# A change to a kernel

A Trainium2 kernel in raw Bass. Each change is traced through the code before it is run; then its result is given, and at the end why.

## The inputs

From the reference program:

~~~python
D_MODEL = 1024
BATCH = 1
SEQ = 1024
DEPTH = 1
DEC_BATCH = 8
DEC_SEQ = 8
PAST_LEN = 4096
PAGE_SIZE = 128
HEAD_DIM = 64
MIX_WIDTH = D_MODEL
RWKV_WIDTH = MIX_WIDTH // 2
ATTN_WIDTH = MIX_WIDTH - RWKV_WIDTH
RWKV_HEADS = RWKV_WIDTH // HEAD_DIM
ATTN_HEADS = ATTN_WIDTH // HEAD_DIM
DECAY_LORA = 32
AAA_LORA = 32
GATE_LORA = 96
RWKV_PROJ = 3 * RWKV_WIDTH + DECAY_LORA + AAA_LORA + GATE_LORA
IN_PROJ = RWKV_PROJ + 3 * ATTN_WIDTH
DILATED = ((128, 1), (512, 4), (2048, 16))
WIN_MAX = 2048
ROPE_THETA = 10000.0
N_GROUPS = 4
EXPERTS_PER_GROUP = 8
N_EXPERTS = N_GROUPS * EXPERTS_PER_GROUP
TOP_K_INNER = 2
EXPERT_FF = 256
PLE_DIM = 256
RMS_EPS = 1e-6
LNX_EPS = 1e-5 * HEAD_DIM
NEG_INF = -1e30
kernel_name = 'hymba_rwkv7_dilated_hmoe_step'
~~~

The reference program's inputs, by name, type and shape:

~~~text
x_prompt: float32 [1, 1024, 1024]
x_sample: float32 [8, 8, 1024]
cache_k_win: float32 [1, 8, 2048, 8, 64]
cache_v_win: float32 [1, 8, 2048, 8, 64]
state_wkv: float32 [1, 8, 8, 64, 64]
state_shift: float32 [1, 8, 1696]
p_prompt: float32 [1, 1, 1024, 256]
p_sample: float32 [1, 8, 8, 256]
norm_mix: float32 [1, 1024]
w_in: float32 [1, 1024, 3232]
mu_shift: float32 [1, 1696]
decay_w0: float32 [1, 512]
decay_w2: float32 [1, 32, 512]
iclr_a0: float32 [1, 512]
iclr_a2: float32 [1, 32, 512]
gate_g2: float32 [1, 96, 512]
k_k: float32 [1, 512]
k_a: float32 [1, 512]
r_k: float32 [1, 8, 64]
lnx_w: float32 [1, 512]
lnx_b: float32 [1, 512]
attn_out_norm: float32 [1, 512]
w_out: float32 [1, 1024, 1024]
norm_ffn: float32 [1, 1024]
router_group_w: float32 [1, 1024, 4]
router_group_b: float32 [1, 4]
router_expert_w: float32 [1, 1024, 32]
router_expert_b: float32 [1, 32]
expert_w_gate: float32 [1, 32, 1024, 256]
expert_w_up: float32 [1, 32, 1024, 256]
expert_w_down: float32 [1, 32, 256, 1024]
norm_ple: float32 [1, 1024]
ple_gate_w: float32 [1, 1024, 1024]
ple_proj: float32 [1, 256, 1024]
norm_final: float32 [1024]
~~~

## The kernel

This version passes the check below. Parts that the changes do not touch are left out, as marked.

~~~python
import numpy as np
import concourse.bass as bass
from concourse import mybir
from contextlib import ExitStack
D = 1024
KD = D // 128
S = 1024
NB, NT = 8, 8
TS = NB * NT
T = S + TS
CW = 64
NC = S // CW
NCH = NC + 1
# ... lines 14 to 19 left out
TT = 9
CHUNKS = [(0, 352), (352, 352), (704, 384)]
LOGC = float(np.exp(np.float64(-0.5)))
# ... lines 23 to 29 left out
PC = {}
# ... lines 31 to 36 left out
PCN = _at
def dyn(ap, i):
    return ap[:, bass.ds(i, 1)]
def shift_out(act, bank, n, raw, out, rest):
    a, w = CHUNKS[n]
    prompt = min(w, S - a)
    act.activation(out[:, a:a + w], bank[:, 0:w], ACT.Copy, scale=rest)
    return raw_out(act, bank, n, raw)
def shift_in(dve, raw, edge, ends, ends_ready, out, mu):
    rp, rs = raw[:, 0:S + 1], raw[:, S + 1:].rearrange("p (b t) -> p b t", b=NB)
    os_ = out[:, S:T].rearrange("p (b t) -> p b t", b=NB)
    dve.tensor_copy(rs[:, :, 0:1], edge.unsqueeze(2))
    dve.tensor_copy(ends.unsqueeze(2), rs[:, :, NT:NT + 1]).then_inc(ends_ready, 1)
    dve.scalar_tensor_tensor(out=out[:, 0:S], in0=rp[:, 0:S], scalar=mu, in1=out[:, 0:S], op0=ALU.mult, op1=ALU.add)
    dve.drain()
    return dve.scalar_tensor_tensor(out=os_, in0=rs[:, :, 0:NT], scalar=mu, in1=os_, op0=ALU.mult, op1=ALU.add)
def raw_out(act, bank, n, raw, rows=128):
# ... lines 54 to 60 left out
def inputs(nc, g):
    with ExitStack() as ctx:
        sb = lambda n, s: ctx.enter_context(nc.sbuf_tensor(n, s, f32))
        sem = g.sems["inputs"].__getitem__
        bank = g.bank
# ... lines 66 to 71 left out
        rows = (128, 32)
        x_in = [sem(f"x{i}") for i in range(6)]
        squared, summed, stripped, spread, meaned, rooted, normed, w_in, done, evac, tail, tail_evac, first, mixed, mixed_b, params = (
            sem(n) for n in NAMES["inputs"][6:])
        with nc.Block() as block:
# ... lines 77 to 118 left out
                def out(n):
                    act.wait_ge(done, n + 1)
                    raw_out(act, bank[3 + n], n, raw[0]).then_inc(evac, 1)
# ... lines 122 to 145 left out
            def _(pe):
# ... lines 147 to 159 left out
                def lora(n, ks):
                    a, w = CHUNKS[n]
                    for k in ks:
                        pe.wait_ge(normed, KD * n + k + 1)
                        mm = pe.matmul(bank[3 + n][:, 0:w], wl[:, k, 0:128], g.uT[:, k, a:a + w], start=(k == 0), stop=(k == KD - 1))
                        if k == KD - 1:
                            mm.then_inc(done, 1)
                def keys(n, ks):
                    a, w = CHUNKS[n]
                    for k in ks:
                        mm = pe.matmul(bank[n][:, 0:w], g.w3[:, 128 * (KD + k):128 * (KD + k) + 128], g.uT[:, k, a:a + w], start=(k == 0), stop=(k == KD - 1))
                        if k == KD - 1:
                            mm.then_inc(g.sems["early"]["k_mm"], 1)
# ... lines 173 to 243 left out
def rwkv(nc, g):
    with ExitStack() as ctx:
        sb = lambda n, s: ctx.enter_context(nc.sbuf_tensor(n, s, f32))
# ... lines 247 to 253 left out
        k, kk, v, tmp, lw, icl = (g.mixed[:, a:a + T] for a in range(3 * T, 9 * T, T))
        cum, cumb = sb("cum", [128, T]), sb("cumb", [128, T])
        bon = [sb(f"bon{i}", [128, T]) for i in range(2)]
        ar, bk = sb("ar", [128, NCH, 2, CW]), sb("bk", [128, NCH, 2, CW])
# ... lines 258 to 269 left out
        chunk_gain, seq_gain = sb("chunk_gain", [128, 2, NC]), sb("seq_gain", [128, 2, NB])
        bank = g.bank
        flat = lambda x: x.rearrange("p c t -> p (c t)")
        c3 = lambda x: x.rearrange("p (c t) -> p c t", c=NCH)
        gain, gain_before, gain_inv = cum, cumb, lw
# ... lines 275 to 280 left out
        key_rows, key_spread = flat(bv[:, :, :])[0:2 * TT, 0:128], tmp
        SPANS = ((0, 512), (512, 512), (1024, T - 1024))
        PARTS3 = ((0, 320), (320, 384), (704, 384))
# ... lines 284 to 304 left out
        at = {z: x for x, z in enumerate(SLOTS)}
# ... lines 306 to 310 left out
        CENTER, NORM_SPREAD, KEY_SPREAD = (7, 2, 3), (7, 2, 3), (2, 3, 7)
        center_bank = lambda j, n: bank[(7, 1, 0)[n] if j == J - 1 else CENTER[n]]
        param = lambda name, j: g.prm[:, PC[name] + j:PC[name] + j + 1]
        before = lambda j: j - 1 if j >= 1 else None
        after = lambda j: j + 1 if j + 1 < J else None
        def jobs(j):
            found = []
            if after(j) is not None:
                found += [(q, 0, j + 1) for q in "wa"]
                if j >= 0:
                    found += [("k", 0, j + 1)]
# ... lines 322 to 328 stand in the diff
                found += [("g", n, j - 1) for n in range(3)]
            if j == J - 1:
                found += [("q", 2, None)] + [("h", n, None) for n in range(3)]
# ... lines 332 to 338 stand in the diff
        def wait_made(engine, j, x):
            engine.wait_ge(s["b_slot"], NS * j + x + 1)
        def wait_read(engine, j, x):
            engine.wait_ge(free[x % 2], USES * j + x // 2 + 1)
        with nc.Block() as block:
            @block.sync
            def _(sp):
                def load_w3(q, j):
                    sp.dma_start(w3[:, KIND[q], :, :], g.d_wrkv[j, KIND[q]]).then_inc(s["w3_" + q], 16)
                def load_wwa(j):
                    sp.dma_start(wwa[j % 2][:, :], g.d_w2a2[:, 128 * j:128 * j + 128]).then_inc(wwa_in[j % 2], 16)
# ... lines 350 to 353 left out
                def spread_rows(rows, out, made, n, stored, landed):
                    sp.wait_ge(s[made], n)
                    sp.dma_start(g.rows[:, :, :].rearrange("h a t -> (h a) t"), rows).then_inc(s[stored], 16)
# ... lines 357 to 362 left out
                def next_w3(q, j):
                    if j + 1 < J:
                        sp.wait_ge(s[q + "_mm"], 3 * j + 3)
# ... lines 366 to 371 left out
                for j in range(-1, J + 1):
                    jn, jp = after(j), before(j)
                    if j == J:
                        sp.wait_ge(s["a_rkr"], J)
# ... lines 376 to 379 left out
                        sp.wait_ge(s["c_sev"], (NC + 1) * (J - 1) + NB + 4)
                    if jp is not None:
                        sp.wait_ge(s["c_sev"], (NC + 1) * (jp + 1))
                        sp.dma_start(g.o_pwkv[128 * jp:128 * jp + 128, :], st[:, NC % 2, :]).then_inc(g.c_outs, 16)
# ... lines 384 to 404 left out
                    if jn == J - 1:
                        for q in "rkv":
                            sp.wait_ge(s[q + "_mm"], 3 * J)
# ... lines 408 to 415 left out
            def _(pe):
                def head_sums(of, out):
                    for tt in range(TT):
                        n = rows_of(tt)
                        mm = pe.matmul(out[0:n, 2 * tt:2 * tt + 2], of[:, 128 * tt:128 * tt + n], g.headsel[:, :], start=True, stop=True)
                    return mm
                def sums_in_rows(of, out):
                    order = (0, TT - 1) + tuple(range(1, TT - 1))
                    for tt in order:
                        n = rows_of(tt)
                        mm = pe.matmul(out[0:2 * TT, 0:n], strip[:, TT - 1 - tt:3 * TT - 1 - tt], of[:, 128 * tt:128 * tt + n],
                                       start=(tt == order[0]), stop=(tt == order[-1]))
                    return mm
                def spread(of, out, part):
                    for tt in range(4 * part, min(4 * part + 4, TT)):
                        n = rows_of(tt)
                        for h in range(2):
                            mm = pe.matmul(out[E * h:E * h + E, 128 * (tt % 4):128 * (tt % 4) + n],
                                           of[0:n, 2 * tt + h:2 * tt + h + 1].broadcast_to([n, E]), g.ident[0:n, 0:n], start=True, stop=True)
                    return mm
                def project(q, n, p, out, rows):
                    a, w = CHUNKS[n]
                    for kd in rows:
                        mm = pe.matmul(out[:, 0:w], w3[:, KIND[q], kd, :], g.uT[:, kd, a:a + w], start=(kd == 0), stop=(kd == KD - 1))
                    if rows[-1] == KD - 1:
                        mm.then_inc(s[q + "_mm"], 1)
                def job(j, q, n, rows=range(KD)):
                    todo = jobs(j)
                    i = [z[:2] for z in todo].index((q, n))
                    p = todo[i][2]
                    a, w = CHUNKS[n]
                    out = bank[4 + i % 3]
                    if rows[0] == 0 and i >= 3:
                        qb, nb, pb = todo[i - 3]
                        if pb is None:
                            pe.wait_ge(s["t_ev"], nb + 1)
                        else:
                            pe.wait_ge(s[qb + "_ev"], 3 * pb + nb + 1)
                    elif rows[0] == 0 and j == J:
                        pe.wait_ge(s["t_ev"], 6)
                    if q in "wa":
                        at_ = slice(0, 32) if q == "w" else slice(32, 64)
                        pe.matmul(out[:, 0:w], wwa[p % 2][at_, :], g.tw[at_, a:a + w], start=True, stop=True).then_inc(s[q + "_mm"], 1)
                    elif q == "g":
                        if n == 0:
                            pe.wait_ge(wg_in[p % 2], 16 * (p // 2 + 1))
                        pe.matmul(out[:, 0:w], wg2[p % 2][:, :], g.sg[:, a:a + w], start=True, stop=True).then_inc(s["g_mm"], 1)
                    else:
                        if n == 0 and rows[0] == 0:
                            pe.wait_ge(s["w3_" + q], 16 * (p + 1))
                        project(q, n, p, out, rows)
# ... lines 467 to 485 left out
                def slot(j, x):
# ... lines 487 to 515 left out
                    elif z[0] == "start":
                        pe.wait_ge(s0_in[j % 2], 16 * (j // 2 + 1))
                        pe.wait_ge(s["a_ar1"], j + 1)
# ... lines 519 to 526 left out
                    elif z[0] == "bonus":
                        a, w = CHUNKS[z[1]]
                        pe.wait_ge(s["a_rkr"], j + 1)
                        mm = pe.matmul(out[:, 0:w], g.headones[:, :], tmp[:, a:a + w], start=True, stop=True)
                    elif z[0] == "gm":
                        pe.wait_ge(s["a_bk"], j + 1)
# ... lines 533 to 553 left out
                    else:
# ... lines 555 to 557 left out
                        for c in range(c0, c0 + m):
                            for hh in range(2):
                                o = (c - c0) * CW
                                if z[0] == "turned":
                                    mm = pe.matmul(out[hs(hh), o:o + CW], ar[hs(hh), c, 0, :], g.ident[hs(hh), hs(hh)], start=True, stop=True)
                                else:
                                    mm = pe.matmul(out[hs(hh), o:o + CW], wt[hs(hh), c, :], xa[j % 2][hs(hh), xs(hh, c), :], start=True, stop=True)
                    mm.then_inc(s["b_slot"], made)
                halves = (range(0, 4), range(4, 8))
                def first_jobs(j):
                    jn = after(j)
# ... lines 569 to 574 stand in the diff
                    def group(n):
                        if 0 <= j < J:
                            slot(j, 2 * n)
# ... lines 578 to 581 left out
                            attention_part(2 * KD + n - 10)
                    if 0 <= j < J:
# ... lines 584 to 593 stand in the diff
                            job(j, "a", n)
                        group(n)
# ... lines 596 to 602 stand in the diff
                            pe.wait_ge(s["d_sq"], 3 * jp + 3)
                            pe.wait_ge(s["d_in"], jp + 1)
                            (sums_in_rows if own and ahead else head_sums)(squares, bank[3]).then_inc(s["d_var"], 1)
                    if behind and not ahead:
                        pe.wait_ge(s["d_rec"], jp + 1)
                        for part in range(3):
                            spread(stat, bank[NORM_SPREAD[part]], part).then_inc(s["d_bc"], 1)
                    for n in range(6):
                        if ahead:
                            job(j, "r", n // 2, halves[n % 2])
                        if behind and n == 1:
                            for i in range(3):
                                job(j, "g", i)
# ... lines 616 to 626 stand in the diff
                        group(15 + n)
                    group(19)
                def products_am(j):
                    pe.wait_ge(s["a_k"], j + 1)
                    pe.wait_ge(s["r_ev"], 3 * j + 3)
# ... lines 632 to 667 left out
                def step_u(j, c):
# ... lines 669 to 671 left out
                    if c < NC:
                        pe.wait_ge(s["c_sev"], (NC + 1) * j + c + 1)
# ... lines 674 to 681 left out
                    if c == NC:
                        pe.wait_ge(s["c_sev"], (NC + 1) * (j + 1))
# ... lines 684 to 705 left out
                def inverse_and_steps(j):
# ... lines 707 to 722 left out
                    pe.wait_ge(s["a_query"], jp + 1)
# ... lines 724 to 753 left out
                    pe.wait_ge(s["c_um"], jp + 1)
                    pe.wait_ge(s["c_yev"], 2 * (jp + 1))
# ... lines 756 to 763 stand in the diff
            @block.scalar
            def _(act):
                def shift_out(j, q, n, b):
                    a, w = CHUNKS[n]
                    prompt = min(w, S - a)
                    col = J * KIND[q] + j
                    act.wait_ge(s[q + "_mm"], 3 * j + n + 1)
                    act.activation(OUT[q][:, a:a + w], b[:, 0:w], ACT.Copy, scale=rest[:, col:col + 1])
                    end = act.activation(RAW[q][:, 1 + a:1 + a + prompt], b[:, 0:prompt], ACT.Copy)
                    if prompt < w:
                        rs = RAW[q][:, S + 1:].rearrange("p (b t) -> p b t", b=NB)
                        end = act.activation(rs[:, :, 1:NT + 1], b[:, prompt:w].rearrange("p (b t) -> p b t", b=NB), ACT.Copy)
                    end.then_inc(s[q + "_ev"], 1)
                def attention_out(m):
                    i, n = m // 3, m % 3
# ... lines 779 to 793 stand in the diff
                        x = at[z]
                        b = bank[x % 2]
# ... lines 796 to 809 left out
                        else:
# ... lines 811 to 813 left out
                            end = act.activation((bv if z[0] == "bv" else wt)[:, c0:c0 + m, :], b[:, 0:m * CW].rearrange("p (c x) -> p c x", c=m), ACT.Copy)
                        end.then_inc(free[x % 2], 1)
                    def query_out():
                        act.wait_ge(s["a_ar1"], j + 1)
                        act.activation(query[:, :, :], ar[:, :, 1, :], ACT.Copy).then_inc(s["a_query"], 1)
# ... lines 819 to 825 stand in the diff
                        act.wait_ge(s["a_v"], jn)
# ... lines 827 to 834 stand in the diff
                        side(("turn",))
                    if j == J - 1:
                        act.wait_ge(s["a_rkr"], J)
                        attention_out(0)
                    if behind:
                        if jp:
                            act.wait_ge(g.rw_out, 16 * jp)
                        for n, (a, w) in enumerate(CHUNKS):
# ... lines 843 to 852 left out
                    if ahead:
                        act.wait_ge(s["a_cum"], jn + 1)
                        act.activation(gain_before[:, :], cumb[:, :], ACT.Exp, scale=-LOGC)
                        out("k", 1)
                    if behind:
                        act.wait_ge(s["d_eps"], jp + 1)
                        rows = norm_rows if ahead else stat[:, :]
                        act.activation(rows, rows, ACT.Sqrt).then_inc(s["d_root"], 1)
# ... lines 861 to 863 left out
                    if ahead:
# ... lines 865 to 867 left out
                        act.activation(gain[:, :], cum[:, :], ACT.Exp, scale=-LOGC).then_inc(s["a_exp"], 1)
                        act.wait_ge(s["a_kk"], jn + 1)
                        if behind:
                            act.wait_ge(s["n_stored"], 16 * (jp + 1))
                        act.activation(tmp[:, :], kk[:, :], ACT.Square).then_inc(s["a_sq"], 1)
# ... lines 873 to 876 left out
                    if own:
                        side(("bk", 2))
# ... lines 879 to 886 stand in the diff
                        out("r", 1)
                    if own:
                        side(("bk", 3))
# ... lines 890 to 892 left out
                    if own:
                        side(("turned", 2))
# ... lines 895 to 903 stand in the diff
                            act.wait_ge(s["d_bcx"], jp + 1)
                        if ahead:
# ... lines 906 to 927 left out
                def steps(j):
# ... lines 929 to 934 left out
                    for c in range(NCH):
                        act.wait_ge(s["c_u"], NCH * j + c + 1)
                        act.activation(uv[0:64, c, :, :], g.banks[0:64, 0:2, 0:E], ACT.Copy).then_inc(s["c_uev"], 1)
                        if c < NC:
                            act.activation(faded[:, :], st[:, c % 2, :], ACT.Copy, scale=chunk_gain[:, j % 2, c:c + 1]).then_inc(s["c_faded"], 1)
                        parts(1)
                        if c < NC and c % 8 == 7:
                            act.wait_ge(s["c_y"], NCH * j + c + 1)
                            act.activation(yT[:, (c - 7) * CW:(c + 1) * CW], bank[3][:, :], ACT.Copy).then_inc(s["c_yev"], 1)
                        if j == J - 1 and c in (4, 9):
                            attention_out(3 + c // 9)
                        parts(1)
                    act.wait_ge(s["c_y"], NCH * (j + 1))
# ... lines 948 to 955 stand in the diff
                    else:
                        for h in range(PARTS):
                            inverse_turned(0, h)
                    between(j)
            @block.vector
            def _(dve):
                def br(m, n):
                    return m.unsqueeze(1).broadcast_to([128, n, m.shape[-1]])
                def b3(b, m):
                    return b[:, 0:m * CW].rearrange("p (c t) -> p c t", c=m)
                def shift_in(j, q, part):
                    a, w = PARTS3[part]
                    w = min(w, S - a)
                    raw, out, mu = RAW[q], OUT[q], param(MU[q], j)
                    dve.wait_ge(s[q + "_ev"], 3 * j + part + 1)
                    if part == 2:
                        rs = raw[:, S + 1:].rearrange("p (b t) -> p b t", b=NB)
                        dve.tensor_copy(rs[:, :, 0:1], g.edges[:, J * KIND[q] + j, :].unsqueeze(2))
                        dve.tensor_copy(g.ends[:, J * KIND[q] + j, :], raw[:, S::NT + 1]).then_inc(s["ends"], 1)
                    end = dve.scalar_tensor_tensor(out=out[:, a:a + w], in0=raw[:, a:a + w], scalar=mu, in1=out[:, a:a + w], op0=ALU.mult, op1=ALU.add)
                    if part == 2:
                        dve.drain()
                        os_ = out[:, S:T].rearrange("p (b t) -> p b t", b=NB)
                        end = dve.scalar_tensor_tensor(out=os_, in0=rs[:, :, 0:NT], scalar=mu, in1=os_, op0=ALU.mult, op1=ALU.add)
                    return end
                def scan(j, n):
# ... lines 982 to 993 stand in the diff
                    dve.drain()
# ... lines 995 to 1001 stand in the diff
                    def pairs(q):
                        x = at[("gm", q)]
                        c0, c1 = 4 * q, min(4 * q + 4, NCH)
                        wait_made(dve, j, x)
                        for hh in range(2):
                            dve.tensor_tensor(gm[:, c0:c1, hh, :], bank[hh][:, 0:128 * (c1 - c0)].rearrange("p (c x) -> p c x", c=c1 - c0),
                                              br(g.m_pair[:, 0 if c1 <= NC else 1, :], c1 - c0), ALU.mult).then_inc(free[hh], 1)
# ... lines 1009 to 1018 left out
                    if own:
# ... lines 1020 to 1028 left out
                        if ahead:
                            scan(jn, 0)
                        for n, (a, w) in enumerate(CHUNKS):
# ... lines 1032 to 1039 stand in the diff
                    if own:
                        pairs(0)
                    if ahead:
                        decay(jn)
                        keys(jn, 0)
                    if own:
# ... lines 1046 to 1056 left out
                    if behind:
                        dve.wait_ge(s["d_root"], jp + 1)
                        rows = norm_rows if ahead else stat[:, :]
                        dve.reciprocal(rows, rows).then_inc(s["d_rec"], 1)
# ... lines 1061 to 1076 left out
                    if behind:
                        dve.drain()
                        dve.scalar_tensor_tensor(out=cen, in0=cen, scalar=param("lnx_b", jp), in1=bon[jp % 2][:, :], op0=ALU.add, op1=ALU.add)
                    if behind:
                        dve.drain()
                        for n, (a, w) in enumerate(CHUNKS):
                            dve.wait_ge(s["g_mm"], 3 * jp + n + 1)
# ... lines 1084 to 1116 stand in the diff
                        shift_in(jn, "r", 2)
# ... lines 1118 to 1138 stand in the diff
                    for sub in range(2):
                        dve.wait_ge(s["b_am"], 2 * j + sub + 1)
# ... lines 1141 to 1159 left out
                def inverse_and_steps(j):
# ... lines 1161 to 1170 left out
                    if j < J:
                        first_parts(j)
                        shift_in(j, "v", 2).then_inc(s["a_v"], 1)
# ... lines 1174 to 1177 left out
                    for c in range(NCH):
                        parts(1)
                        if c < NC:
                            dve.wait_ge(s["c_s"], (NC + 1) * jp + c + 1)
                            dve.wait_ge(s["c_faded"], NC * jp + c + 1)
# ... lines 1183 to 1192 left out
                    dve.wait_ge(s["c_s"], (NC + 1) * (jp + 1))
                    dve.tensor_tensor(sn[:, :, :], bank[3][:, :].rearrange("p (b e) -> p b e", b=NB), s0[jp % 2][:, :, :], ALU.add)
                    dve.drain()
                    dve.tensor_tensor(sn[:, :, :], sn[:, :, :], seq_gain[:, jp % 2, :].unsqueeze(2).broadcast_to([128, NB, E]), ALU.mult).then_inc(s["d_in"], 1)
# ... lines 1197 to 1201 left out
                for h in range(2):
                    dve.memset(strip[hs(h), TT * (h + 1) - 1:TT * (h + 1)], 1.0)
# ... lines 1204 to 1210 stand in the diff
SCALE = E ** -0.5
NSEL = 1280
KB = NSEL // 128
def attention(nc, g):
    with ExitStack() as ctx:
        sb = lambda n, s: ctx.enter_context(nc.sbuf_tensor(n, s, f32))
        bank = g.bank
# ... lines 1218 to 1256 left out
        at = {}
# ... lines 1258 to 1265 left out
        with nc.Block() as block:
# ... lines 1267 to 1311 left out
            def _(pe):
                def project(j):
                    if j:
                        pe.wait_ge(s["q_w"], 16 * j)
                    else:
                        pe.wait_ge(g.qkv_in, 16)
                    for i in range(2 if j else 0):
                        for n, (a, w) in enumerate(CHUNKS):
                            if i and n:
                                pe.wait_ge(free[n - 1], uses(n - 1) * j)
                            for k in range(KD):
                                mm = pe.matmul(bank[QK[i][n]][:, 0:w], w3[:, k, i, :], g.uT[:, k, a:a + w], start=(k == 0), stop=(k == KD - 1))
                            mm.then_inc(s["q_mm"], 1)
                    if j:
                        pe.wait_ge(s["s_oev"], 2 * j)
                    value_tiles(j, 0, (0, 1, 2, 3))
                    if j == 0:
                        value_tiles(j, 2, (4, 5, 6))
                def value_tiles(j, p, tiles):
                    t0, m, b = VJ[p]
                    for t in tiles:
                        rows = min(128, T - 128 * t)
# ... lines 1334 to 1385 left out
                def spread(j, half):
                    x, = at["spread", half]
                    pe.wait_ge(s["s_rt"], 8 * j + 4 * half + 4)
                    wait_slot_free(pe, j, x)
                    for q in range(4):
                        for hh in range(2):
                            u = 8 * half + 2 * q + hh
                            mm = pe.matmul(bank[x % 2][hs(hh), 128 * q:128 * q + 128], rtotal[:, u:u + 1].broadcast_to([128, E]), g.ident[:, :],
                                           start=True, stop=True)
                    mm.then_inc(s["s_slot"], 1)
# ... lines 1396 to 1477 left out
            def _(act):
# ... lines 1479 to 1481 left out
                for j in range(J):
# ... lines 1483 to 1493 left out
                    def values_out(p):
                        t0, m, b = VJ[p]
                        act.wait_ge(s["v_mm"], v_count(j, p))
                        rows = min(128, T - 128 * t0)
# ... lines 1498 to 1540 left out
            def _(dve):
# ... lines 1542 to 1619 left out
                def normalise(j, half):
# ... lines 1621 to 1623 left out
                    cols = slice(512 * half, 512 * half + 512)
# ... lines 1625 to 1665 left out
G, EPG, NE, FF = 4, 8, 32, 256
# ... lines 1667 to 1685 left out
WSIZE = 2 * KD * FF + 2 * D
def rows_of(t):
    return min(128, T - 128 * t)
def split_weights(x):
    gate, up, down = x[:, 0:KD * FF], x[:, KD * FF:2 * KD * FF], x[:, 2 * KD * FF:WSIZE]
    cols = lambda v: v.rearrange("p (k f) -> p k f", k=KD)
# ... lines 1692 to 1699 left out
    at = bass.ds(e, 1)
# ... lines 1701 to 1704 left out
def feed_forward(nc, g):
    with ExitStack() as ctx:
        sb = lambda n, s, d=f32: ctx.enter_context(nc.sbuf_tensor(n, s, d))
        bank = g.bank
        wo = g.wo
        w0, w1, w3 = g.w01[:, 0:WSIZE], g.w01[:, WSIZE:2 * WSIZE], sb("we3", [128, WSIZE])
        weights = [split_weights(x) for x in (w0, w1, g.cache[:, 0:WSIZE], w3[:, :])]
        gain, junk = w1[:, 0:D], w1[:, D:2 * D]
# ... lines 1713 to 1716 left out
        at = 2 * D + 2 * T
# ... lines 1718 to 1754 left out
        with nc.Block() as block:
# ... lines 1756 to 1808 left out
            def _(pe):
                def project(t, parts=(0, 1)):
# ... lines 1811 to 2031 left out
            def _(dve):
# ... lines 2033 to 2041 left out
                def added(t):
                    r = rows_of(t)
                    part = lambda n, i: bank[2 * n + i][:, :] if t < TT - 1 else bank[2 * n][TS * i:TS * i + TS, :]
                    for i in range(2):
                        cols = slice(512 * i, 512 * i + 512)
# ... lines 2047 to 2049 left out
                    for i in range(2):
                        cols = slice(512 * i, 512 * i + 512)
# ... lines 2052 to 2235 left out
def later_passes(nc, g):
    with ExitStack() as ctx:
        sb = lambda n, s, d=f32: ctx.enter_context(nc.sbuf_tensor(n, s, d))
        bank = g.bank
# ... lines 2240 to 2343 left out
                    dve.tensor_copy(row[:, :, :], local[:, :, :]).then_inc(s["rows"], 1)
# ... lines 2345 to 2362 left out
def finish(nc, g):
    with ExitStack() as ctx:
        sb = lambda n, s: ctx.enter_context(nc.sbuf_tensor(n, s, f32))
        sem = g.sems["finish"].__getitem__
        bank = g.bank
# ... lines 2368 to 2377 left out
        with nc.Block() as block:
# ... lines 2379 to 2474 left out
            def _(act):
# ... lines 2476 to 2482 left out
                for t in range(TT):
# ... lines 2484 to 2489 left out
                    for i in range(2):
                        gate = bank[4 + 2 * (t % 2) + i][:, :] if t < TT - 1 else bank[4 + 2 * (t % 2)][TS * i:TS * i + TS, :]
# ... lines 2492 to 2498 left out
def masks():
# ... lines 2500 to 2522 left out
    own = np.arange(TS)[None, :]
# ... lines 2524 to 2535 left out
def lay_out(i):
    a = {k: np.asarray(v) for k, v in i.items()}
    x = np.concatenate([a["x_prompt"].reshape(S, D), a["x_sample"].reshape(TS, D)], 0)
    cols = np.zeros((128, PCN), np.float32)
    def put(name, v):
        k = -(-v.size // 128)
        for n in range(k):
            part = v[128 * n:128 * n + 128]
# ... lines 2544 to 2597 left out
def build(nc, g):
    with ExitStack() as ctx:
        sb = lambda n, s, d=f32: ctx.enter_context(nc.sbuf_tensor(n, s, d))
        g.banks = ctx.enter_context(nc.psum_tensor("banks", [128, 8, 512], f32))
        g.bank = [g.banks[:, i, :] for i in range(8)]
# ... lines 2603 to 2618 left out
        g.rows = nc.dram_tensor("head_rows", (2, TT, 128), f32, kind="Internal").ap()
# ... lines 2620 to 2688 left out
~~~

## The check

Each version is built for the chip and then run in the instruction-level simulator with its race detector on. The run must end, and the outputs must be finite and agree with the reference within bounds. A version can fail by a data race, a semaphore race, a deadlock, NaN or inf, wrong values, a read of memory that it has not written, or a refusal by the build. The simulator fills memory that was never written with NaN and refuses most reads of bytes that still belong to an earlier tile.

## Change 1, to the kernel above

~~~diff
--- before.py
+++ after.py
@@ -322,7 +322,7 @@
                 found += [(q, n, j + 1) for n in (1, 2) for q in "wa"]
                 if j >= 0:
                     found += [("k", n, j + 1) for n in (1, 2)]
-                found += [("r", 0, j + 1)]
+                found += [("r", 0, j + 1)] if j >= 0 else []
             if j == J - 1:
                 found += [("q", 0, None), ("q", 1, None)]
             if before(j) is not None:
@@ -332,7 +332,7 @@
             if after(j) is not None:
                 found += [("r", n, j + 1) for n in (1, 2)] + [("v", n, j + 1) for n in range(2)]
             return found
-        job_bank = lambda j, q, n: n if (j, q) == (-1, "k") else next(4 + i % 3 for i, z in enumerate(jobs(j)) if z[:2] == (q, n))
+        job_bank = lambda j, q, n: n if (j, q) == (-1, "k") else 3 if (j, q, n) == (-1, "r", 0) else next(4 + i % 3 for i, z in enumerate(jobs(j)) if z[:2] == (q, n))
         s = g.sems["rwkv"] | g.sems["early"]
         free = (s["b_free0"], s["b_free1"])
         wwa_in, wg_in, s0_in = (s["wwa_in0"], s["wwa_in1"]), (s["wg_in0"], s["wg_in1"]), (s["s0_in0"], s["s0_in1"])
@@ -569,6 +569,27 @@
                     pe.wait_ge(wwa_in[jn % 2], 16 * (jn // 2 + 1))
                     job(j, "w", 0)
                     job(j, "a", 0)
+                def opening():
+                    def first_r(rows):
+                        pe.wait_ge(s["w3_r"], 16)
+                        project("r", 0, 0, bank[job_bank(-1, "r", 0)], rows)
+                    pe.wait_ge(wwa_in[0], 16)
+                    for n, rows in enumerate((range(0, 3), range(3, 6), range(6, KD))):
+                        job(-1, "w", n)
+                        job(-1, "a", n)
+                        first_r(rows)
+                    job(-1, "r", 1)
+                    pe.wait_ge(s["a_sq"], 1)
+                    head_sums(tmp, bank[7]).then_inc(s["a_ss"], 1)
+                    job(-1, "r", 2, halves[0])
+                    pe.wait_ge(s["r_ev"], 1)
+                    pe.wait_ge(s["k_ev"], 3)
+                    pe.wait_ge(s["a_rec"], 1)
+                    for part in range(3):
+                        spread(kstat, bank[KEY_SPREAD[part]], part).then_inc(s["a_nb"], 1)
+                    job(-1, "r", 2, halves[1])
+                    job(-1, "v", 0)
+                    job(-1, "v", 1)
                 def between(j):
                     jn, jp = after(j), before(j)
                     ahead, behind, own = jn is not None, jp is not None, 0 <= j < J
@@ -584,10 +605,9 @@
                         pe.wait_ge(s["b_xev"], PER["x"] * (j + 1))
                         pe.wait_ge(s["b_tev"], PER["t"] * (j + 1))
                         pe.wait_ge(s["v_ev"], 3 * j + 3)
-                    if ahead and j <= 0:
+                    if j == 0:
                         first_jobs(j)
-                        if j == 0:
-                            job(j, "k", 0)
+                        job(j, "k", 0)
                     for n in range(3):
                         if ahead and n:
                             job(j, "w", n)
@@ -596,7 +616,7 @@
                     if behind and ahead or j == J - 1:
                         centers(jp)
                     for n in range(6):
-                        if ahead and j >= 0 and n >= 2:
+                        if ahead and n >= 2:
                             job(j, "k", n // 2, halves[n % 2])
                         group(3 + n)
                         if behind and n == 3:
@@ -616,11 +636,7 @@
                         group(9 + n)
                         if ahead and n == 1:
                             pe.wait_ge(s["a_sq"], jn + 1)
-                            (sums_in_rows if own and ahead else head_sums)(tmp, bank[7]).then_inc(s["a_ss"], 1)
-                        if ahead and not own and n == 3:
-                            pe.wait_ge(s["a_rec"], jn + 1)
-                            for part in range(3):
-                                spread(kstat, bank[KEY_SPREAD[part]], part).then_inc(s["a_nb"], 1)
+                            sums_in_rows(tmp, bank[7]).then_inc(s["a_ss"], 1)
                     for n in range(4):
                         if ahead:
                             job(j, "v", n // 2, halves[n % 2])
@@ -756,8 +772,7 @@
                     for hh in range(2):
                         mm = pe.matmul(bank[3][hs(hh), :], bkt[:, NC, hh, :], uvm[:, hh, :, :], start=True, stop=True)
                     mm.then_inc(s["c_s"], 1)
-                pe.wait_ge(s["ready"], 1)
-                between(-1)
+                opening()
                 for j in range(J + 1):
                     inverse_and_steps(j)
                     between(j)
@@ -779,15 +794,40 @@
                     a, w = CHUNKS[n]
                     act.wait_ge(s["t_mm"], m + 1)
                     act.activation((g.qr, g.kr)[i][:, a:a + w], bank[job_bank(J - 1, "qh"[i], n)][:, 0:w], ACT.Copy).then_inc(s["t_ev"], 1)
+                def lora(j, n):
+                    a, w = CHUNKS[n]
+                    for q in "wa":
+                        act.wait_ge(s[q + "_mm"], 3 * (j + 1) + n + 1)
+                        act.activation((lw if q == "w" else icl)[:, a:a + w], bank[job_bank(j, q, n)][:, 0:w], ACT.Sigmoid,
+                                       bias=param("w0" if q == "w" else "a0", j + 1)).then_inc(s[q + "_ev"], 1)
+                def opening():
+                    def out(q, n):
+                        shift_out(0, q, n, bank[job_bank(-1, q, n)])
+                    lora(-1, 0)
+                    act.wait_ge(s["ready"], 1)
+                    out("k", 0)
+                    lora(-1, 1)
+                    out("k", 1)
+                    lora(-1, 2)
+                    out("k", 2)
+                    out("r", 0)
+                    act.wait_ge(s["a_kk"], 1)
+                    act.activation(tmp[:, :], kk[:, :], ACT.Square).then_inc(s["a_sq"], 1)
+                    out("r", 1)
+                    act.wait_ge(s["a_max"], 1)
+                    act.activation(kstat[:, :], kstat[:, :], ACT.Sqrt).then_inc(s["a_root"], 1)
+                    act.wait_ge(s["a_cum"], 1)
+                    act.activation(gain_before[:, :], cumb[:, :], ACT.Exp, scale=-LOGC)
+                    act.activation(gain_inv[:, :], cum[:, :], ACT.Exp, scale=LOGC)
+                    act.drain()
+                    act.activation(gain[:, :], cum[:, :], ACT.Exp, scale=-LOGC).then_inc(s["a_exp"], 1)
+                    out("r", 2)
+                    out("v", 0)
+                    out("v", 1)
+                    shift_out(0, "v", 2, bank[0])
                 def between(j):
                     jn, jp = after(j), before(j)
                     ahead, behind, own = jn is not None, jp is not None, 0 <= j < J
-                    def lora(n):
-                        a, w = CHUNKS[n]
-                        for q in "wa":
-                            act.wait_ge(s[q + "_mm"], 3 * jn + n + 1)
-                            act.activation((lw if q == "w" else icl)[:, a:a + w], bank[job_bank(j, q, n)][:, 0:w], ACT.Sigmoid,
-                                           bias=param("w0" if q == "w" else "a0", jn)).then_inc(s[q + "_ev"], 1)
                     def out(q, n):
                         shift_out(jn, q, n, bank[job_bank(j, q, n)])
                     def side(z):
@@ -819,7 +859,7 @@
                     if own and not ahead:
                         query_out()
                     if ahead:
-                        lora(0)
+                        lora(j, 0)
                     if own:
                         side(("start",))
                     if ahead and jn:
@@ -827,8 +867,8 @@
                         act.wait_ge(s["a_rkr"], jn)
                         out("k", 0)
                     if ahead:
-                        lora(1)
-                        lora(2)
+                        lora(j, 1)
+                        lora(j, 2)
                     if own and ahead:
                         query_out()
                     if own:
@@ -879,8 +919,7 @@
                         side(("v", 2))
                     if ahead:
                         act.wait_ge(s["a_max"], jn + 1)
-                        rows = key_rows if own else kstat[:, :]
-                        act.activation(rows, rows, ACT.Sqrt).then_inc(s["a_root"], 1)
+                        act.activation(key_rows, key_rows, ACT.Sqrt).then_inc(s["a_root"], 1)
                     if own:
                         side(("turned", 1))
                     if ahead:
@@ -895,9 +934,8 @@
                         side(("bk", 4))
                         side(("v", 4))
                     if ahead:
-                        if own:
-                            wait_read(act, j, at[("bonus", 1)])
-                            wait_read(act, j, at[("bonus", 2)])
+                        wait_read(act, j, at[("bonus", 1)])
+                        wait_read(act, j, at[("bonus", 2)])
                         out("v", 0)
                     if own:
                         if behind and ahead:
@@ -948,8 +986,7 @@
                     act.activation(yT[:, S:T], bank[2][:, 0:CW], ACT.Copy).then_inc(s["c_last"], 1)
                     if j == J - 1:
                         attention_out(5)
-                act.wait_ge(s["ready"], 1)
-                between(-1)
+                opening()
                 for j in range(J + 1):
                     if j:
                         steps(j - 1)
@@ -982,12 +1019,12 @@
                     a, w = PARTS3[n]
                     dve.wait_ge(s["w_ev"], 3 * j + n + 1)
                     dve.tensor_tensor_scan(cum[:, a:a + w], g.keep[:, a:a + w], lw[:, a:a + w], 0.0, ALU.mult, ALU.add)
-                def decay(j):
+                def decay(j, gate=r):
                     dve.drain()
                     dve.tensor_tensor(cumb[:, :], cum[:, :], lw[:, :], ALU.subtract).then_inc(s["a_cum"], 1)
                     dve.wait_ge(s["a_ev"], 3 * j + 3)
-                    dve.tensor_scalar(r[:, :], icl[:, :], -1.0, param("k_a", j), ALU.add, ALU.mult)
-                def keys(j, part):
+                    dve.tensor_scalar(gate[:, :], icl[:, :], -1.0, param("k_a", j), ALU.add, ALU.mult)
+                def key_in(j, part):
                     a, w = PARTS3[part]
                     cols = slice(a, a + w)
                     shift_in(j, "k", part)
@@ -995,7 +1032,48 @@
                     end = dve.tensor_scalar(kk[:, cols], k[:, cols], param("k_k", j), None, ALU.mult)
                     if part == 2:
                         end.then_inc(s["a_kk"], 1)
-                    dve.scalar_tensor_tensor(out=k[:, cols], in0=r[:, cols], scalar=1.0, in1=k[:, cols], op0=ALU.add, op1=ALU.mult)
+                def key_gated(part, gate=r):
+                    a, w = PARTS3[part]
+                    cols = slice(a, a + w)
+                    dve.scalar_tensor_tensor(out=k[:, cols], in0=gate[:, cols], scalar=1.0, in1=k[:, cols], op0=ALU.add, op1=ALU.mult)
+                def keys(j, part):
+                    key_in(j, part)
+                    key_gated(part)
+                def factors(j):
+                    dve.drain()
+                    dve.wait_ge(s["a_exp"], j + 1)
+                    dve.scalar_tensor_tensor(out=ar[:, :, 0, :], in0=c3(kk[:, :]), scalar=-1.0, in1=c3(gain_before[:, :]), op0=ALU.mult, op1=ALU.mult)
+                    dve.tensor_tensor(bk[:, :, 0, :], c3(tmp[:, :]), c3(gain_inv[:, :]), ALU.mult).then_inc(s["a_k"], 1)
+                    dve.tensor_tensor(bk[:, :, 1, :], c3(k[:, :]), c3(gain_inv[:, :]), ALU.mult).then_inc(s["a_bk"], 1)
+                    dve.tensor_copy(chunk_gain[:, j % 2, :].unsqueeze(2), c3(gain[:, :])[:, 0:NC, CW - 1:CW])
+                    dve.tensor_copy(seq_gain[:, j % 2, :].unsqueeze(2), gain[:, S:T].rearrange("p (b t) -> p b t", b=NB)[:, :, NT - 1:NT])
+                    dve.drain()
+                    dve.tensor_tensor(ar[:, :, 1, :], c3(r[:, :]), c3(gain[:, :]), ALU.mult).then_inc(s["a_ar1"], 1)
+                    dve.scalar_tensor_tensor(out=tmp[:, :], in0=r[:, :], scalar=param("r_k", j), in1=k[:, :], op0=ALU.mult, op1=ALU.mult).then_inc(s["a_rkr"], 1)
+                    shift_in(j, "v", 0)
+                    shift_in(j, "v", 1)
+                def opening():
+                    for part in range(3):
+                        scan(0, part)
+                        key_in(0, part)
+                    decay(0, v)
+                    dve.drain()
+                    for part in range(3):
+                        key_gated(part, v)
+                    dve.wait_ge(s["a_ss"], 1)
+                    dve.tensor_scalar(kstat[:, 0:16], bank[7][:, 0:16], 1e-24, None, ALU.max)
+                    dve.tensor_scalar(kstat[0:64, 16:18], bank[7][0:64, 16:18], 1e-24, None, ALU.max).then_inc(s["a_max"], 1)
+                    dve.wait_ge(s["a_root"], 1)
+                    dve.reciprocal(kstat[:, :], kstat[:, :]).then_inc(s["a_rec"], 1)
+                    shift_in(0, "r", 0)
+                    shift_in(0, "r", 1)
+                    for n, (a, w) in enumerate(SPANS):
+                        dve.wait_ge(s["a_nb"], n + 1)
+                        dve.tensor_tensor(kk[:, a:a + w], kk[:, a:a + w], bank[KEY_SPREAD[n]][:, 0:w], ALU.mult)
+                    dve.drain()
+                    dve.tensor_tensor(tmp[:, :], kk[:, :], icl[:, :], ALU.mult)
+                    shift_in(0, "r", 2)
+                    factors(0)
                 def between(j):
                     jn, jp = after(j), before(j)
                     ahead, behind, own = jn is not None, jp is not None, 0 <= j < J
@@ -1032,8 +1110,6 @@
                             x = at[("bonus", n)]
                             wait_made(dve, j, x)
                             dve.tensor_tensor(bon[j % 2][:, a:a + w], bank[x % 2][:, 0:w], v[:, a:a + w], ALU.mult).then_inc(free[x % 2], 1)
-                    if ahead and not own:
-                        scan(jn, 0)
                     if ahead:
                         scan(jn, 1)
                         scan(jn, 2)
@@ -1084,33 +1160,21 @@
                             dve.tensor_tensor(cen[:, a:a + w], cen[:, a:a + w], bank[job_bank(j, "g", n)][:, 0:w], ALU.mult).then_inc(s["g_ev"], 1)
                     if ahead:
                         dve.wait_ge(s["a_ss"], jn + 1)
-                        if own:
-                            dve.tensor_scalar(key_rows, bank[7][0:2 * TT, 0:128], 1e-24, None, ALU.max).then_inc(s["a_max"], 1)
-                        else:
-                            dve.tensor_scalar(kstat[:, 0:16], bank[7][:, 0:16], 1e-24, None, ALU.max)
-                            dve.tensor_scalar(kstat[0:64, 16:18], bank[7][0:64, 16:18], 1e-24, None, ALU.max).then_inc(s["a_max"], 1)
+                        dve.tensor_scalar(key_rows, bank[7][0:2 * TT, 0:128], 1e-24, None, ALU.max).then_inc(s["a_max"], 1)
                         shift_in(jn, "r", 0)
                     if ahead:
                         dve.wait_ge(s["a_root"], jn + 1)
-                        rows = key_rows if own else kstat[:, :]
-                        dve.reciprocal(rows, rows).then_inc(s["a_rec"], 1)
+                        dve.reciprocal(key_rows, key_rows).then_inc(s["a_rec"], 1)
                     if own:
                         last_chunk("z16", 1)
                     if own:
                         pairs(3)
                     if ahead:
-                        if own:
-                            shift_in(jn, "r", 1)
-                            dve.wait_ge(s["k_landed"], 32 * jn)
-                            dve.tensor_tensor(kk[:, :], kk[:, :], key_spread, ALU.mult)
-                        else:
-                            for n, (a, w) in enumerate(SPANS):
-                                dve.wait_ge(s["a_nb"], n + 1)
-                                dve.tensor_tensor(kk[:, a:a + w], kk[:, a:a + w], bank[KEY_SPREAD[n]][:, 0:w], ALU.mult)
+                        shift_in(jn, "r", 1)
+                        dve.wait_ge(s["k_landed"], 32 * jn)
+                        dve.tensor_tensor(kk[:, :], kk[:, :], key_spread, ALU.mult)
                         dve.drain()
                         dve.tensor_tensor(tmp[:, :], kk[:, :], icl[:, :], ALU.mult)
-                        if not own:
-                            shift_in(jn, "r", 1)
                     if own:
                         last_chunk("x16", 1)
                     if ahead:
@@ -1118,21 +1182,9 @@
                     if own:
                         pairs(4)
                     if ahead:
-                        if own:
-                            wait_made(dve, j, at[("v", 4)])
-                            dve.wait_ge(s["a_query"], j + 1)
-                        dve.drain()
-                        dve.wait_ge(s["a_exp"], jn + 1)
-                        dve.scalar_tensor_tensor(out=ar[:, :, 0, :], in0=c3(kk[:, :]), scalar=-1.0, in1=c3(gain_before[:, :]), op0=ALU.mult, op1=ALU.mult)
-                        dve.tensor_tensor(bk[:, :, 0, :], c3(tmp[:, :]), c3(gain_inv[:, :]), ALU.mult).then_inc(s["a_k"], 1)
-                        dve.tensor_tensor(bk[:, :, 1, :], c3(k[:, :]), c3(gain_inv[:, :]), ALU.mult).then_inc(s["a_bk"], 1)
-                        dve.tensor_copy(chunk_gain[:, jn % 2, :].unsqueeze(2), c3(gain[:, :])[:, 0:NC, CW - 1:CW])
-                        dve.tensor_copy(seq_gain[:, jn % 2, :].unsqueeze(2), gain[:, S:T].rearrange("p (b t) -> p b t", b=NB)[:, :, NT - 1:NT])
-                        dve.drain()
-                        dve.tensor_tensor(ar[:, :, 1, :], c3(r[:, :]), c3(gain[:, :]), ALU.mult).then_inc(s["a_ar1"], 1)
-                        dve.scalar_tensor_tensor(out=tmp[:, :], in0=r[:, :], scalar=param("r_k", jn), in1=k[:, :], op0=ALU.mult, op1=ALU.mult).then_inc(s["a_rkr"], 1)
-                        shift_in(jn, "v", 0)
-                        shift_in(jn, "v", 1)
+                        wait_made(dve, j, at[("v", 4)])
+                        dve.wait_ge(s["a_query"], j + 1)
+                        factors(jn)
                 def first_parts(j):
                     cs = lambda sub: slice(8 * sub, 8 * sub + 8)
                     x = xa[j % 2]
@@ -1204,7 +1256,7 @@
                 dve.memset(raw_kv[:, 0:1], 0.0)
                 dve.memset(raw_r[:, 0:1], 0.0).then_inc(s["ready"], 1)
                 dve.drain()
-                between(-1)
+                opening()
                 for j in range(J + 1):
                     inverse_and_steps(j)
                     between(j)
~~~

### Trace

1. Hunks in order.
   - `jobs`: ("r",0) leaves the list for j=-1.
   - `job_bank`: (-1,"r",0) becomes bank 3.
   - PE: a new `opening()`; `between` loses its j=-1 branches; the PE wait on `ready` goes.
   - ACT: `lora(j,n)` is hoisted and an `opening()` is added; `ready` is waited after the first lora; `own` tests go.
   - DVE: `decay` takes a gate tensor, `keys` is split, `factors` is split out, and an `opening()` uses v as the gate; the j=-1 branches go.

2. Job banks for the first pass.
   - Old list: w0,a0,w1,a1,w2,a2,r0,r1,r2,v0,v1. With `4 + i % 3` this gave r0=4, r1=5, r2=6, v0=4, v1=5.
   - New list: w0=4, a0=5, w1=6, a1=4, w2=5, a2=6, r1=4, r2=5, v0=6, v1=4, with r0 in 3.
   - For j=0 the visible list is w0,a0,k0,w1,a1,w2,a2,k1,k2,r0,r1,r2,v0,v1, assuming the unprinted head of the loop is as printed. There r0..r2 are i=9..11 (4,5,6), v0=4, v1=5. Three g jobs leave this unchanged modulo 3.
   - So every old pass ended with r2 in 6 and the v chunks in 4 and 5. Only the new opening ends with v0 in 6 and v1 in 4.

3. Are the waits inside `job` right for the new list? a1 (i=3) waits w_ev>=1, w2 waits a_ev>=1, a2 waits w_ev>=2, r1 waits a_ev>=2, r2 waits w_ev>=3, v0 waits a_ev>=3, and v1 waits r_ev>=2. Each names the last user of the bank. The second half of r2 starts at row 4 and skips the wait correctly. Reuse within the opening is closed.

4. Is r0 in bank 3 sound? `first_r` runs rows 0-2, 3-5, 6-7, with start at kd 0 and stop at kd 7. Other matmuls in between go to banks 4-6. The Trainium skill's PSUM page clears has_written only in the bank and quadrants written, so the open group survives. `r_mm` rises once. ACT reads bank 3 on r_mm>=1, and the spread into bank 3 waits `r_ev`>=1. Earlier use of bank 3 by the inputs block is ended by the block boundary on which the old code also relied for bank 4: it waited only for the DVE's `ready`, though ACT had drained that bank.

5. Deadlock? ACT goes w0,a0,k0,w1,a1,k1,w2,a2,k2,r0, then waits `a_kk`. DVE needs w_ev 3 and k_ev 3 for `a_kk`, both raised before that wait. PE reaches r1 with a_ev 2, then waits `a_sq`. ACT squares, PE sums (`a_ss`), and DVE raises `a_max`. ACT takes the root after r1, whose matmul preceded the sums. DVE raises `a_rec`, and PE spreads and finishes r2. DVE waits a_nb 1..3, then r_ev 3; ACT waits a_cum, already raised, then r_mm 3. No cycle appears.

6. Does the gate in v collide with ACT's writes to v? `decay(0, v)` writes v and `key_gated` reads it, all before `a_max`. ACT passes `act.wait_ge(s["a_max"], 1)` before `out("v", 0)`. Closed. `raw_kv`, which appears to be shared by k and v, is read by `key_in` before `a_kk`, also ahead of that write.

7. Same-engine hazards on DVE: `shift_in` is followed by `dve.drain()` before kk is computed. `decay` drains before cumb, and a drain stands between the gate write and `key_gated`. The tmp product follows a drain after the kk products, and `factors` opens with another. tmp was read by PE before `a_nb`. Safe.

8. ACT exponentials: `a_cum` orders the DVE read of lw before gain_inv overwrites it. The drain stands between the read of cum and its in-place overwrite. `a_exp` follows all three. The k waits for `ready` precede every raw write. PE's opening does not touch `strip`.

9. kstat: the Sqrt covers kstat[:, :] as the old first pass did. Column 16:18 on rows 64-127 depends on an unprinted initialisation that the former call needed too.

10. Removed `own` tests: `ahead` with j in 0..J-1 implies own, and j=J has ahead false. The branches match.

11. Who writes the banks after the opening? `products_am(0)` begins with `pe.wait_ge(s["a_k"], j + 1)` and `pe.wait_ge(s["r_ev"], 3 * j + 3)`. Is `r_ev` 3 needed for data? `a_k` already follows `shift_in(.., "r", 2)` on DVE, which waits r_ev 3. The explicit wait thus reads as a bank release, and in the old map the r chunk still holding its own bank was r2 in bank 6, because 4 and 5 had passed to v0 and v1.

12. What covers bank 6 now? It holds v0. ACT reads it in `out("v", 0)`, issued after `out("r", 2)` has raised r_ev to 3. `a_k` needs kk, tmp, a_exp and r_ev 3, and `shift_in(j, "v", 0)` stands after it in `factors`. Neither wait therefore proves v_ev>=1. A product matmul into bank 6 on these two waits would be unordered with ACT's read of v0. The skill names TensorE writing one bank and quadrant while ScalarE reads it a PSUM collision. v1 in bank 4 would be covered by a wait for v_ev 2, v0 in 6 only if a v wait precedes its first product. The deciding lines 632 to 667 are left out.

13. Everything printed in the opening closes by count. The remaining exposure is the rotation of the v banks against waits shaped for r2 in bank 6. The redundant-looking `r_ev` wait points to bank 6 as the products' first target. The forecast is an unordered PSUM access there, with real uncertainty because the product banks are not printed.

Verdict before the run: it fails with a data race (chance of passing: 42 in 100).

### Result

The version passed the check. It also gave the right result on a Trainium2 chip.

## Why change 1 passed

A near version failed with a data race:

~~~text
RaceCondition: Single-core race (core 0)
WRITE(mixed) without proper synchronization with prior op WRITE(mixed) which is Activation instruction #57, but this WRITE is only synchronized with Activation instructions through #56.
Prior Instruction I-5019 : ACT Activation wait:S[rwkv_r_mm]>=1 out=[dt.float32@mixed_set+1097:[[9792, 128], [1, 352]]] in=[dt.float32@banks_set+1536:[[4096, 128], [1, 352]], 0, dt.float32@rest_set:[[12, 128], [1, 1]], 0] func=ActivationFunctionType.Copy 
[cut]
~~~

From that version to this one:

~~~diff
--- before.py
+++ after.py
@@ -1020,9 +1020,9 @@
                     dve.wait_ge(s["w_ev"], 3 * j + n + 1)
                     dve.tensor_tensor_scan(cum[:, a:a + w], g.keep[:, a:a + w], lw[:, a:a + w], 0.0, ALU.mult, ALU.add)
-                def decay(j):
+                def decay(j, gate=r):
                     dve.drain()
                     dve.tensor_tensor(cumb[:, :], cum[:, :], lw[:, :], ALU.subtract).then_inc(s["a_cum"], 1)
                     dve.wait_ge(s["a_ev"], 3 * j + 3)
-                    dve.tensor_scalar(r[:, :], icl[:, :], -1.0, param("k_a", j), ALU.add, ALU.mult)
+                    dve.tensor_scalar(gate[:, :], icl[:, :], -1.0, param("k_a", j), ALU.add, ALU.mult)
                 def key_in(j, part):
                     a, w = PARTS3[part]
@@ -1033,8 +1033,8 @@
                     if part == 2:
                         end.then_inc(s["a_kk"], 1)
-                def key_gated(part):
+                def key_gated(part, gate=r):
                     a, w = PARTS3[part]
                     cols = slice(a, a + w)
-                    dve.scalar_tensor_tensor(out=k[:, cols], in0=r[:, cols], scalar=1.0, in1=k[:, cols], op0=ALU.add, op1=ALU.mult)
+                    dve.scalar_tensor_tensor(out=k[:, cols], in0=gate[:, cols], scalar=1.0, in1=k[:, cols], op0=ALU.add, op1=ALU.mult)
                 def keys(j, part):
                     key_in(j, part)
@@ -1057,8 +1057,8 @@
                         scan(0, part)
                         key_in(0, part)
-                    decay(0)
+                    decay(0, v)
                     dve.drain()
                     for part in range(3):
-                        key_gated(part)
+                        key_gated(part, v)
                     dve.wait_ge(s["a_ss"], 1)
                     dve.tensor_scalar(kstat[:, 0:16], bank[7][:, 0:16], 1e-24, None, ALU.max)
~~~

The riskiest place is the buffer that holds the key gate in the first pass. ACT's `opening()` now runs `out("r", 0)` before it waits for `a_kk`. `shift_out` therefore writes `r[:, 0:352]` while DVE may be in `decay`. DVE by then has waited only for `w_ev`, `a_ev` and `k_ev`; its first wait on `r_ev` is in `shift_in(0, "r", 0)`, after `a_root`.

The near version called `decay(0)`, so `tensor_scalar` wrote all of `r`. The message names the prior write: the `Copy` behind `S[rwkv_r_mm]>=1`, 352 columns of `mixed_set`, read from bank 3 (offset 1536). The later write is not named; it is likely that `tensor_scalar`. "Through #56" likely is the last `k` copy, reached through `k_ev`.

This version calls `decay(0, v)` and `key_gated(part, v)`. ACT first writes `v` in `out("v", 0)`, behind `act.wait_ge(s["a_max"], 1)`. DVE raises `a_max` after the last `key_gated`, so every use of the gate precedes that write. In the kernel before the change `r` was safe in the first pass likely because its copies came later in ACT's order, behind a wait on DVE; part of that order is not printed. The deciding rule, from the message, is that two engines' writes to the same bytes need a semaphore between them.

The trace in hindsight. The forecast was wrong. Steps 11 to 13 went wrong: "The redundant-looking `r_ev` wait points to bank 6 as the products' first target." No printed line puts a product there. The trace took the intent of a wait as evidence of a bank, then ranked that guess above everything it had closed. The printed waits showed only that `r_ev` reaches 3, not which bank follows it, so they supported no finding. The passing run reports no such race, and the chip gave the right result.

The bank map of step 2, the thresholds of step 3 and the order of step 5 recount correctly. Step 6 closed the access that matters, `v` against `out("v", 0)`, with `a_max`. No step asked why the gate had moved: `out("r", 0)` stands before the `a_kk` wait in ACT's `opening()`, while `decay` defaults to `gate=r`. Comparing those two printed places would have shown both the hazard and its cure, and that the edit was aimed at it.

To carry over. When a copy-out is moved earlier on one engine, check every scratch use of its destination on the other engines, and find the semaphore after the last such use that the copy waits for. A wait whose purpose is unclear is not evidence of a bank conflict.
